# A change to a kernel

A Trainium2 kernel in Tile for eight cores. Each change is traced through the code before it is run; then its result is given, and at the end why.

## The inputs

From the reference program:

~~~python
D_MODEL = 2048
BATCH = 1
SEQ = 256
DEPTH = 2
N_A_LAYERS = DEPTH // 2
N_B_LAYERS = DEPTH - N_A_LAYERS
CONV_WIDTH = 31
CONV_DIM = D_MODEL
HEAD_DIM = 128
N_HEADS = D_MODEL // HEAD_DIM
ATTN_DIM = N_HEADS * HEAD_DIM
DILATED_GROUPS = ((128, 1), (512, 4), (2048, 16))
N_GROUPS = len(DILATED_GROUPS)
BLOCK = 128
N_BUCKETS = 32
MAX_EXACT = N_BUCKETS // 2
MAX_DISTANCE = 2048
EPS = 1e-6
kernel_name = "yoco_conformer_dilated_hybrid"
_drawn_inputs = setup_float32
def setup_float32(seed: int = 0) -> dict:
    key = jax.random.key(0)
    ks = jax.random.split(key, 16)
    f32 = jnp.float32
    D, E = D_MODEL, CONV_DIM
    nrm = lambda k, shape, scale: jax.random.normal(k, shape, f32) * scale
    return {
        "x": nrm(ks[0], (BATCH, SEQ, D), 1.0),
        "a_norm": 1.0 + nrm(ks[1], (N_A_LAYERS, D), 0.02),
        "a_w_in": nrm(ks[2], (N_A_LAYERS, D, 3 * E), D ** -0.5),
        "a_conv_w": nrm(ks[3], (N_A_LAYERS, CONV_WIDTH, E), CONV_WIDTH ** -0.5),
        "a_conv_b": nrm(ks[4], (N_A_LAYERS, E), 0.02),
        "a_ln_g": 1.0 + nrm(ks[5], (N_A_LAYERS, E), 0.02),
        "a_ln_b": nrm(ks[6], (N_A_LAYERS, E), 0.02),
        "a_w_out": nrm(ks[7], (N_A_LAYERS, E, D), E ** -0.5),
        "kv_norm": 1.0 + nrm(ks[8], (D,), 0.02),
        "w_kv": nrm(ks[9], (D, 2 * N_GROUPS * ATTN_DIM), D ** -0.5),
        "b_norm": 1.0 + nrm(ks[10], (N_B_LAYERS, D), 0.02),
        "b_w_in": nrm(ks[11], (N_B_LAYERS, D, (N_GROUPS + 1) * ATTN_DIM), D ** -0.5),
        "b_w_out": nrm(ks[12], (N_B_LAYERS, ATTN_DIM, D), ATTN_DIM ** -0.5),
        "rel_bias": nrm(ks[13], (N_BUCKETS, N_HEADS), 0.2),
        "final_norm": 1.0 + nrm(ks[14], (D,), 0.02),
    }
def setup_float32(seed=0):
    import zlib
    import numpy as np
    out = dict(_drawn_inputs(seed))
    spreads = {}
    factors = {'a_norm': 5.271,
     'a_conv_b': 3.67,
     'a_ln_g': 6.616,
     'a_ln_b': 7.917,
     'kv_norm': 8.0,
     'b_norm': 8.0,
     'rel_bias': 3.376,
     'final_norm': 2.785}
    for name, (base, spread) in spreads.items():
        noise = np.random.default_rng([zlib.crc32(name.encode()), seed]).standard_normal(out[name].shape)
        drawn = base * np.exp(spread * noise) if base else spread * noise
        out[name] = __import__('jax').numpy.asarray(drawn.astype(out[name].dtype))
    for name, factor in factors.items():
        out[name] = (out[name] * factor).astype(out[name].dtype)
    return out
def setup_inputs():
    return {k: jnp.asarray(v).astype(jnp.bfloat16) for k, v in setup_float32(0).items()}
~~~

## The kernel

This version passes the check below. Parts that the changes do not touch are left out, as marked.

~~~python
import math
import ml_dtypes
import numpy as np
from concourse import bass, mybir
BF = mybir.dt.bfloat16
HF = mybir.dt.float16
F32 = mybir.dt.float32
ACT = mybir.ActivationFunctionType
ALU = mybir.AluOpType
AX = mybir.AxisListType
ENG = mybir.EngineType
D = 2048
S = 256
KT = 16
TAPS = 31
PAD = TAPS - 1
EPS = 1e-6
HD = 128
NG = 3
NEG = -1.0e30
GROUP = [list(range(8))]
ALL = ("core_a", "core_b", "hbm")
# ... lines 23 to 35 left out
def _bucket(d):
    if d < 16:
        return d
    v = np.float32(math.log(d / 16.0) / math.log(2048 / 16) * 16)
    return min(16 + int(v), 31)
def _tables():
    onehot = np.zeros((32, 384), np.float32)
    mask = np.zeros((2, NG, 384), np.float32)
    for x in range(384):
        d = 255 - x
        if d >= 0:
            onehot[_bucket(d), x] = 1.0
        for g, (win, dil) in enumerate(((128, 1), (512, 4), (2048, 16))):
            ok = d >= 0 and d % dil == 0 and d // dil <= win // dil
            mask[:, g, x] = 0.0 if ok else NEG
    return onehot, mask
def kernel(tc, ins, outs):
# ... lines 53 to 57 left out
    with (
        tc.tile_pool(name="cst", bufs=1) as cst,
        tc.tile_pool(name="wts", bufs=8) as wts,
        tc.tile_pool(name="act", bufs=1) as sb,
        tc.tile_pool(name="tmp", bufs=2) as tmp,
        tc.tile_pool(name="drm", bufs=1, space=bass.MemoryType.DRAM) as drm,
        tc.tile_pool(name="ps", bufs=3, space=bass.MemoryType.PSUM) as ps,
        tc.tile_pool(name="psb", bufs=2, space=bass.MemoryType.PSUM) as psb,
        tc.tile_pool(name="pso", bufs=1, space=bass.MemoryType.PSUM) as pso,
    ):
        st_all = sb.tile([8, 2, 2, 256], BF, name="st_all")
        y_all = sb.tile([128, 2, 8, 2, 128], HF, name="y_all")
        ss_all = sb.tile([8, 2, 2, 128], BF, name="ss_all")
        xk_all = sb.tile([128, 2, 8, 2, 128], HF, name="xk_all")
        xb_all = sb.tile([128, 2, 8, 2, 128], HF, name="xb_all")
        o_all = y_all
        f_all = xk_all[:].rearrange("p h r c f -> p h r (c f)").bitcast(BF)
        fs_all = sb.tile([128, 2, 8, 2], F32, name="fs_all")
# ... lines 76 to 82 left out
        ):
            sems = list(cc.sems)
            def bcast(out_ap, in_ap, pattern):
                sem = sems.pop(0)
                inc = cc.remote_dma_broadcast_einops(out_ap, in_ap, remote_sem=sem, repeat=pattern)
                trig = cc.last_trigger
                cc.wait_inc(sem, inc, acquire=[out_ap])
                return trig
            def after(inst, dep):
                tc.add_manual_dep(
                    inst.ins,
                    dep.ins.name,
                    mybir.DependencyInfo(mybir.DependencyClass.Sync, mybir.DependencyReason.DATA),
                    reason="dma pacing",
                )
            g = nc.gpsimd
            rows = cst.tile([16, 128], BF, name="rows")
            rows_c = cst.tile([64, 128], BF, name="rows_c")
            pid = nc.sync.partition_id()
            x_d = ins["x"].rearrange("o (t p) d -> p (o t) d", p=128)
            xin = [tmp.tile([128, D], BF, tag="xs", bufs=3, name="xin%d" % h) for h in range(2)]
# ... lines 104 to 106 left out
            rows_p = cst.tile([16, 128], BF, name="rows_p")
            nc.vector.memset(rows_p[:], 0.0)
            def wload(name, view, parts=2, dep=None):
                t = wts.tile([128, KT, 256], BF, tag="w", name=name)
                v = view.rearrange("(k p) e -> p k e", p=128)
                n = KT // parts
                for i in range(parts):
                    di = nc.sync.dma_start(out=t[:, i * n:(i + 1) * n, :], in_=v[:, i * n:(i + 1) * n, :])
                    if dep is not None:
                        after(di, dep)
                return t
            def colsl(w, part):
                return w[:, bass.ds(pid * 256 + part * D, 256)]
            class Halves:
                def __init__(self, name, view):
                    self.t = wts.tile([128, KT, 256], BF, tag="w", name=name)
                    self.v = view.rearrange("(k p) e -> p k e", p=128)
                def __getitem__(self, i):
                    return self.t[i]
                def load(self, i, dep=None, parts=2):
                    n = KT // parts
                    di = nc.sync.dma_start(out=self.t[:, i * n:(i + 1) * n, :], in_=self.v[:, i * n:(i + 1) * n, :])
                    if dep is not None:
                        after(di, dep)
            a_w = ins["a_w_in"][0]
            w_b = Halves("w_b", colsl(a_w, 1))
            w_b.load(0, parts=4)
            nc.sync.dma_start(out=rows[0:16, :], in_=ins["a_norm"][0, :].rearrange("(k p) -> k p", p=128))
            nc.scalar.dma_start(out=rows_c[0:62, :], in_=ins["a_conv_w"][0].rearrange("i (c p) -> (i c) p", p=128))
            for i in range(1, 4):
                w_b.load(i, parts=4)
            w_a = wload("w_a", colsl(a_w, 0), 4)
            for i, nm in enumerate(("a_conv_b", "a_ln_g", "a_ln_b", "kv_norm", "b_norm")):
# ... lines 140 to 144 left out
            idb = cst.tile([128, 128], BF, name="idb")
# ... lines 146 to 149 left out
            idf = cst.tile([128, 128], F32, name="idf")
            g.tensor_copy(idf[:], idb[:])
            xr = sb.tile([128, 2, 256], BF, name="xr")
            nc.sync.dma_start(out=xr[:], in_=ins["x"][:, :, bass.ds(pid * 256, 256)].rearrange("o (t p) d -> p (o t) d", p=128))
            oh = cst.tile([32, 384], BF, name="oh")
            nc.sync.dma_start(out=oh[:], in_=oh_d[:, :])
            rb = cst.tile([32, 2], BF, name="rb")
            nc.sync.dma_start(out=rb[:], in_=ins["rel_bias"][:, :])
            mk = cst.tile([2 * NG, 384], F32, name="mk")
            nc.sync.dma_start(out=mk[:], in_=mask_d.rearrange("a b f -> (a b) f"))
            gf = cst.tile([128, 256], BF, name="gf")
            nc.sync.dma_start(out=gf[:], in_=ins["final_norm"][:].partition_broadcast(128))
            jrev = cst.tile([128, 128], BF, name="jrev")
            nc.sync.dma_start(out=jrev[:], in_=jrev_d[:, :])
            w_oa = wts.tile([128, KT, 256], BF, tag="w", name="w_oa")
            oa_v = ins["a_w_out"][0].rearrange("(k p) e -> p k e", p=128)
            nc.sync.dma_start(out=w_oa[:, 0:8, :], in_=oa_v[:, 0:8, :])
            w_kv = ins["w_kv"]
            w_v = [Halves("w_v%d" % i, colsl(w_kv, 2 * i + 1)) for i in range(NG)]
            idh = cst.tile([128, 128], HF, name="idh")
            g.tensor_copy(idh[:], idf[:])
            wz_t = cst.tile([128, 512], BF, name="wz_t")
            nc.vector.memset(wz_t[:], 0.0)
            epsb = cst.tile([128, 1], F32, name="epsb")
            nc.vector.memset(epsb[:], EPS)
            mean_c = cst.tile([128, 1], BF, name="mean_c")
            nc.vector.memset(mean_c[:], 1.0 / D)
            mean_h = cst.tile([128, 1], HF, name="mean_h")
            nc.vector.memset(mean_h[:], 1.0 / D)
            ones8 = cst.tile([8, 128], BF, name="ones8")
            nc.vector.memset(ones8[:], 1.0)
            onesb = cst.tile([128, 128], BF, name="onesb")
            nc.vector.memset(onesb[:], 1.0)
            sc_bc = sb.tile([128, 2, 256], F32, name="sc_bc")
            rbA = sb.tile([128, 2, 128], F32, name="rbA")
            sci_tok = sb.tile([128, 2], F32, name="sci_tok")
            pw = pso.tile([128, 512], F32, tag="po", name="pw")
            def warm(n, m):
                for i in range(n):
                    nc.tensor.matmul(pw[:, 0:m], wz_t[:, 0:128], wz_t[:, 0:m], start=True, stop=True)
            warm(8, 512)
            def rstd_from(out, ms, tmp_tile):
                nc.scalar.activation(tmp_tile, ms, ACT.Ln, bias=epsb[:], scale=1.0)
                nc.scalar.activation(out, tmp_tile, ACT.Exp, scale=-0.5)
            def sg1(e, in_, **kw):
                nc.scalar.activation(e, in_, ACT.Exp, scale=-1.0, **kw)
            def sg2(e):
                nc.vector.tensor_scalar(e, e, 1e18, 1.0, ALU.min, ALU.add)
            def sg3(e):
                nc.scalar.activation(e, e, ACT.Ln)
                nc.scalar.activation(e, e, ACT.Exp, scale=-1.0)
            def sigmoid(e, in_):
                sg1(e, in_)
                sg2(e)
                sg3(e)
            prm_a = cst.tile([128, 96], F32, name="prm_a")
            prm = cst.tile([128, 16], F32, name="prm")
            hT = sb.tile([128, 2, KT, 128], HF, tag="hT", name="hT")
            rss = []
            xss = []
            def x_sq(h, ssa, q, on_act, cs=None):
                cs = cs or slice(q * 512, (q + 1) * 512)
                sq = tmp.tile([128, 512], BF, tag="sqj%d" % on_act, name="sq")[:, 0:cs.stop - cs.start]
                if on_act:
                    nc.scalar.activation(sq, xin[h][:, cs], ACT.Square, scale=D ** -0.5, accum_out=ssa[:, q:q + 1])
                else:
                    nc.vector.scalar_tensor_tensor(
                        sq, xin[h][:, cs], 1.0 / D, xin[h][:, cs], ALU.mult, ALU.mult, accum_out=ssa[:, q:q + 1]
                    )
            def x_rs(h, ssa):
                ss = tmp.tile([128, 1], F32, tag="ss", name="ss")
                nc.vector.reduce_sum(ss[:], ssa[:], axis=AX.X)
                rs = tmp.tile([128, 1], F32, tag="rs", name="rs")
                rstd_from(rs[:], ss[:], ss[:])
                rss.append(rs)
                return rs
            def x_diag(rs):
                dd = tmp.tile([128, 2, 128], BF, tag="dd", name="dd")
                nc.vector.tensor_scalar(dd[:, 0, :], idf[:], rs[:], None, ALU.mult)
                nc.vector.scalar_tensor_tensor(dd[:, 1, :], idf[:], rs[:], dd[:, 0, :], ALU.mult, ALU.subtract)
                return dd
            def x_scale(h):
                rs = rss[h]
                sc = tmp.tile([128, 2], F32, tag="sc", name="sc")
                nc.vector.tensor_scalar(sc[:, 0:1], rs[:], 1.0, None, ALU.min)
                nc.vector.reciprocal(sc[:, 1:2], sc[:, 0:1])
                nc.vector.tensor_copy(sci_tok[:, h:h + 1], sc[:, 1:2])
            def x_xs(h, qs, on_act=()):
                xs, rs = xss[h], rss[h]
                for q in qs:
                    cs = slice(q * 512, (q + 1) * 512)
                    if q in on_act:
                        nc.scalar.mul(xs[:, cs], xin[h][:, cs], rs[:])
                    else:
                        nc.vector.tensor_scalar(xs[:, cs], xin[h][:, cs], rs[:], None, ALU.mult)
            def x_tr(h, qs, on_act=(), big=(), late=False):
                for q in qs:
                    if q in big:
                        pt = psb.tile([128, 4, 4, 128], HF, tag="big", name="pt")[:, 0]
                    else:
                        pt = ps.tile([128, 4, 128], HF, tag="pj", name="pt")
                    for j in range(4):
                        k = q * 4 + j
                        nc.tensor.transpose(pt[:, j, :], xss[h][:, k * 128:(k + 1) * 128], idh[:])
                    def ev(q=q, pt=pt):
                        if q in on_act:
                            for j in range(4):
                                k = q * 4 + j
                                nc.scalar.mul(hT[:, h, k, :], pt[:, j, :], prm_a[:, k:k + 1])
                        else:
                            nc.vector.tensor_tensor(
                                hT[:, h, q * 4:q * 4 + 4, :],
                                pt[:, 0:4, :],
                                prm_a[:, q * 4:q * 4 + 4].unsqueeze(2).to_broadcast([128, 4, 128]),
                                ALU.mult,
                            )
                    if late:
                        return ev
                    ev()
            dg = cst.tile([128, 2, TAPS, 128], BF, name="dg")
            pa = ps.tile([128, 512], BF, tag="pj", name="pa")
# ... lines 271 to 273 left out
            ssa0 = tmp.tile([128, 5], F32, tag="ssa0", bufs=1, name="ssa0")
# ... lines 275 to 282 left out
            xss.append(tmp.tile([128, D], HF, tag="xs", bufs=3, name="xs0"))
            x_xs(0, (0, 2, 1, 3), (2,))
            NGT = (TAPS - 1) // 2
            gs = cst.tile([128, NGT, 2], F32, name="gs")
# ... lines 287 to 292 left out
            dgs = cst.tile([128, 2, NGT, 128], HF, name="dgs")
            ssa1 = tmp.tile([128, 4], F32, tag="ssa", name="ssa")
            def pool_diag(out, src, n):
                g.affine_select(
                    out=out,
                    in_=src.unsqueeze(2).to_broadcast([128, n, 128]),
                    compare_op=ALU.is_equal,
                    fill=0.0,
                    base=0,
                    pattern=[[0, n], [-1, 128]],
                    channel_multiplier=1,
                )
            def dve_diag(k, n):
                nc.vector.tensor_tensor(
                    dgs[:, 0, k:k + n, :],
                    idb[:].unsqueeze(1).to_broadcast([128, n, 128]),
                    gs[:, k:k + n, 0:1].to_broadcast([128, n, 128]),
                    ALU.mult,
                )
# ... lines 312 to 315 left out
            def tr0(pool, tag, ks, n, groups):
                pt = pool.tile([128, n, 128], HF, tag=tag, name="pt")
# ... lines 318 to 339 left out
            u = sb.tile([128, 2, PAD + S], HF, name="u")
            nc.vector.memset(u[:, :, 0:PAD], 0.0)
            us = sb.tile([128, 2, (PAD + S) // 2], HF, name="us")
            nc.vector.memset(us[:, :, 0:PAD // 2], 0.0)
            dve_diag(3, 4)
            def newA():
                return ps.tile([128, 2, 128], F32, tag="pj", name="pA")
            def projA(p, w, h, ks=range(KT)):
                ks = list(ks)
                for k in ks:
                    for ct in range(2):
                        nc.tensor.matmul(
                            p[:, ct, :],
                            w[:, k, ct * 128:(ct + 1) * 128],
                            hT[:, h, k, :],
                            start=(k == 0 and ct == 0),
                            stop=(k == KT - 1 and ct == 1),
                        )
            def newE():
                return tmp.tile([128, 2, 128], F32, tag="eb", bufs=3, name="e")
            def u_mul(h, p, sg):
                for ct in range(2):
                    nc.vector.tensor_tensor(
                        u[:, ct, PAD + h * 128:PAD + (h + 1) * 128], p[ct][:, ct, :], sg[:, ct, :], ALU.mult
                    )
            c_sb = sb.tile([128, 2, 2, 128], HF, name="c_sb")
            csq = sb.tile([128, 2, 2, 128], BF, name="csq")
            trig = {}
            marks = {}
            cb = lambda ct: prm[:, 0 + ct:1 + ct]
            lg = lambda ct: prm[:, 2 + ct:3 + ct]
            lb = lambda ct: prm[:, 4 + ct:5 + ct]
            gk = lambda ct: prm[:, 6 + ct:7 + ct]
            gb = lambda ct: prm[:, 8 + ct:9 + ct]
            nlb = lambda ct: prm[:, 10 + ct:11 + ct]
            def params():
                pr = ps.tile([128, 512], BF, tag="pj", name="pr")
                nc.tensor.transpose(pr[:, 0:16], rows_p[:], idb[0:16, 0:16])
                nc.vector.tensor_copy(prm[:], pr[:, 0:16])
                nc.vector.tensor_scalar(prm[:, 10:12], prm[:, 4:6], -1.0, None, ALU.mult)
            def us_add(h):
                lo = (PAD + h * 128) // 2
                v = u[:].rearrange("p c (m t) -> p c m t", t=2)
                nc.vector.tensor_tensor(
                    us[:, :, lo:lo + 64], v[:, :, lo:lo + 64, 0], v[:, :, lo:lo + 64, 1], ALU.add
                )
            def conv(h, ct):
                p = ps.tile([128, 512], F32, tag="pj", name="pc")
                for i in range(TAPS):
                    nc.tensor.matmul(
                        p[:, 0:128],
                        dg[:, ct, i, :],
                        u[:, ct, h * 128 + i:h * 128 + i + 128],
                        start=(i == 0),
                        stop=(i == TAPS - 1),
                    )
                nc.vector.tensor_scalar(c_sb[:, h, ct, :], p[:, 0:128], cb(ct), None, ALU.add)
                nc.scalar.activation(csq[:, h, ct, :], p[:, 0:128], ACT.Square, bias=cb(ct))
            def conv2(h, ct, pool=ps, tag="pj"):
                p = ps.tile([128, 512], F32, tag="pj", name="pc")
                pC = pool.tile([128, 512], F32, tag=tag, name="pcs")
                v = u[:].rearrange("p c (m t) -> p c m t", t=2)
                b = h * 64
                for i in range(0, TAPS, 2):
                    nc.tensor.matmul(
                        p[:, 0:64],
                        dg[:, ct, i, :],
                        v[:, ct, b + i // 2:b + i // 2 + 64, 0],
                        start=(i == 0),
                        stop=(i == TAPS - 1),
                    )
                for i in range(1, TAPS, 2):
                    nc.tensor.matmul(
                        p[:, 64:129],
                        dg[:, ct, i, :],
                        v[:, ct, b + i // 2:b + i // 2 + 65, 1],
                        start=(i == 1),
                        stop=(i == TAPS - 2),
                    )
                for k in range(NGT + 1):
                    nc.tensor.matmul(
                        pC[:, 0:64],
                        dg[:, ct, 0, :] if k == 0 else dgs[:, ct, k - 1, :],
                        us[:, ct, b + k:b + k + 64],
                        start=(k == 0),
                        stop=(k == NGT),
                    )
                c2 = c_sb[:, h, ct, :].rearrange("p (m t) -> p m t", t=2)
                t = tmp.tile([128, 2, 65], F32, tag="ctmp", name="ctmp")
                nc.vector.tensor_copy(t[:, 1, :], p[:, 64:129])
                nc.vector.tensor_tensor(t[:, 0, 0:64], p[:, 0:64], t[:, 1, 1:65], ALU.add)
                nc.vector.scalar_tensor_tensor(c2[:, :, 0], p[:, 0:64], cb(ct), t[:, 1, 0:64], ALU.add, ALU.add)
                nc.vector.scalar_tensor_tensor(c2[:, :, 1], pC[:, 0:64], cb(ct), t[:, 0, 0:64], ALU.add, ALU.subtract)
                nc.scalar.activation(csq[:, h, ct, :], c_sb[:, h, ct, :], ACT.Square)
            def stats(h, mid=None):
                p = psb.tile([128, 1024], F32, tag="big", name="pst")
                for ct in range(2):
                    nc.tensor.matmul(p[0:1, 0:128], mean_h[:], c_sb[:, h, ct, :], start=(ct == 0), stop=(ct == 1))
                if mid is not None:
                    mid()
                for ct in range(2):
                    nc.tensor.matmul(p[0:1, 128:256], mean_c[:], csq[:, h, ct, :], start=(ct == 0), stop=(ct == 1))
                return p
            def hl(p, n, mark):
                st = tmp.tile([1, 2, n], BF, tag="st%d" % n, name="st")
                marks[mark] = nc.scalar.copy(st[:, 0, :], p[0:1, 0:n])
                nc.vector.tensor_tensor(st[:, 1, :], p[0:1, 0:n], st[:, 0, :], ALU.subtract)
                return st
            def stats_send(h, p):
                st = hl(p, 256, "e1%d" % h)
                trig["e1%d" % h] = bcast(
                    st_all[:, h].rearrange("p a f -> p (a f)"), st[:].rearrange("p a f -> p (a f)"), "R p f -> S (R p) f"
                )
            def ln_mm(h):
                p = pso.tile([128, 2, 128], F32, tag="po", name="pl")
                for i in range(2):
                    nc.tensor.matmul(
                        p[:].rearrange("p a b -> p (a b)"), ones8[:], st_all[:, h, i, :], start=(i == 0), stop=(i == 1)
                    )
                return p
            def ln_rs(h, p, mid=None):
                d = tmp.tile([128, 2, 128], F32, tag="d", name="d")
                va = tmp.tile([128, 128], F32, tag="va", name="va")
                nc.scalar.activation(va[:], p[:, 0, :], ACT.Square)
                nc.vector.tensor_tensor(va[:], p[:, 1, :], va[:], ALU.subtract)
                nc.vector.tensor_scalar(va[:], va[:], 0.0, None, ALU.max)
                if mid is not None:
                    mid()
                rstd_from(va[:], va[:], va[:])
                nc.vector.tensor_tensor(
                    d[:], c_sb[:, h, :, :], p[:, 0:1, :].to_broadcast([128, 2, 128]), ALU.subtract
                )
                return d, va
            def ln_x(h, d, va, e, mid=None):
                for ct in range(2):
                    nc.vector.scalar_tensor_tensor(d[:, ct, :], d[:, ct, :], lg(ct), va[:], ALU.mult, ALU.mult)
                    sg1(e[:, ct, :], d[:, ct, :], bias=nlb(ct))
                    if ct == 0 and mid is not None:
                        mid()
            def ez_den(e):
                nc.vector.tensor_scalar(e, e, 4.0e9, 1.0, ALU.min, ALU.add)
            def ln_y(h, d, e, ez, pz, mid=None):
                q = tmp.tile([128, 2, 128], F32, tag="q", name="q")
                y = tmp.tile([128, 2, 128], HF, tag="y", name="y")
                for ct in range(2):
                    ez_den(e[:, ct, :])
                    nc.vector.tensor_tensor(e[:, ct, :], e[:, ct, :], ez[:, ct, :], ALU.mult)
                    sg3(e[:, ct, :])
                for ct in range(2):
                    nc.vector.scalar_tensor_tensor(q[:, ct, :], d[:, ct, :], lb(ct), pz[:, ct, :], ALU.add, ALU.mult)
                if mid is not None:
                    mid()
                for ct in range(2):
                    yi = nc.vector.tensor_tensor(y[:, ct, :], q[:, ct, :], e[:, ct, :], ALU.mult)
                    marks.setdefault("e2%d" % h, yi)
                    trig["e2%d" % h] = bcast(y_all[:, h, :, ct, :], y[:, ct, :], "R p f -> S p R f")
            x1T = sb.tile([128, 2, S], F32, name="x1T")
            xres = sb.tile([128, 2, S], F32, name="xres")
            bsrc = sb.tile([128, 2, 2, 128], HF, name="bsrc")
            def prep_s(h, dd):
                p = psb.tile([128, 1024], F32, tag="big", name="psc")
                for i in range(2):
                    nc.tensor.matmul(p[:, 0:128], onesb[:], dd[:, i, :], start=(i == 0), stop=(i == 1))
                nc.scalar.copy(rbA[:, h, :], p[:, 0:128])
            def prep_c(h):
                x_scale(h)
                nc.vector.tensor_scalar(sc_bc[:, h, 0:128], rbA[:, h, :], 1.0, None, ALU.min)
                nc.vector.reciprocal(sc_bc[:, h, 128:256], sc_bc[:, h, 0:128])
            def prep_x():
                pt = psb.tile([128, 2, 2, 128], BF, tag="big", name="px")
                for h in range(2):
                    for ct in range(2):
                        nc.tensor.transpose(pt[:, ct, h, :], xr[:, h, ct * 128:(ct + 1) * 128], idb[:])
                nc.vector.tensor_copy(xres[:].rearrange("p c (h f) -> p c h f", h=2), pt[:])
            KORD = list(range(0, KT, 2)) + list(range(1, KT, 2))
            def outA(h, ct):
                p = ps.tile([128, 512], F32, tag="pj", name="pO")
                for k in KORD:
                    nc.tensor.matmul(
                        p[:, 0:128],
                        w_oa[:, k, ct * 128:(ct + 1) * 128],
                        y_all[:, h, k // 2, k % 2, :],
                        start=(k == KORD[0]),
                        stop=(k == KORD[-1]),
                    )
                return p
            def outA_ev(h, ct, p, sq):
                hs = slice(h * 128, (h + 1) * 128)
                ksrc = tmp.tile([128, 128], HF, tag="ksrc", name="ksrc")
                nc.vector.tensor_tensor(x1T[:, ct, hs], p[:, 0:128], xres[:, ct, hs], ALU.add)
                nc.vector.scalar_tensor_tensor(
                    ksrc[:], x1T[:, ct, hs], gk(ct), sc_bc[:, h, 0:128], ALU.mult, ALU.mult
                )
                trig["e3%d" % h] = bcast(xk_all[:, h, :, ct, :], ksrc[:], "R p f -> S p R f")
                nc.scalar.activation(sq[:, ct, :], x1T[:, ct, hs], ACT.Square)
                nc.vector.scalar_tensor_tensor(
                    bsrc[:, h, ct, :], x1T[:, ct, hs], gb(ct), sc_bc[:, h, 0:128], ALU.mult, ALU.mult
                )
            def e3b(h):
                trig["e3b%d" % h] = bcast(xb_all[:, h], bsrc[:, h], "R p c f -> S p R c f")
            def ssx(h, sq):
                p = psb.tile([128, 1024], F32, tag="big", name="pss")
                for ct in range(2):
                    nc.tensor.matmul(p[0:1, 0:128], mean_c[:], sq[:, ct, :], start=(ct == 0), stop=(ct == 1))
                st = hl(p, 128, "e3s%d" % h)
                trig["e3s%d" % h] = bcast(
                    ss_all[:, h].rearrange("p a f -> p (a f)"), st[:].rearrange("p a f -> p (a f)"), "R p f -> S (R p) f"
                )
            rbc = sb.tile([128, S], F32, name="rbc")
            rtok = sb.tile([128, 2], F32, name="rtok")
            def rstdB(h):
                p = pso.tile([128, 512], F32, tag="po", name="pr")
                for i in range(2):
                    nc.tensor.matmul(p[:, 0:128], ones8[:], ss_all[:, h, i, :], start=(i == 0), stop=False)
                for i in range(2):
                    nc.tensor.matmul(p[:, 128:129], ss_all[:, h, i, :], ones8[:, 0:1], start=False, stop=(i == 1))
                l1 = tmp.tile([128, 129], F32, tag="l1", name="l1")
                rstd_from(l1[:], p[:, 0:129], l1[:])
                nc.vector.tensor_tensor(rtok[:, h:h + 1], l1[:, 128:129], sci_tok[:, h:h + 1], ALU.mult)
                nc.vector.tensor_tensor(rbc[:, h * 128:(h + 1) * 128], l1[:, 0:128], sc_bc[:, h, 128:256], ALU.mult)
            v_sb = sb.tile([128, 2, NG, 256], BF, name="v_sb")
            def mmV(gi, h):
                p = ps.tile([128, 512], F32, tag="pj", name="pV")
                for k in KORD:
                    nc.tensor.matmul(
                        p[:, 0:256], xk_all[:, h, k // 2, k % 2, :], w_v[gi][:, k, :], start=(k == KORD[0]), stop=(k == KORD[-1])
                    )
                return p
            def evV(gi, h, p):
                nc.scalar.mul(v_sb[:, h, gi, :], p[:, 0:256], rtok[:, h:h + 1])
            def projT(w, src, hd):
                p = ps.tile([128, 512], F32, tag="pj", name="pT")
                for k in KORD:
                    nc.tensor.matmul(
                        p[:, 0:256],
                        w[:, k, hd * 128:(hd + 1) * 128],
                        src[:, :, k // 2, k % 2, :],
                        start=(k == KORD[0]),
                        stop=(k == KORD[-1]),
                    )
                return p
            brev = []
            def bias_rb():
                rb3 = cst.tile([32, 2, NG], BF, name="rb3")
                nc.vector.tensor_copy(rb3[:], rb[:].unsqueeze(2).to_broadcast([32, 2, NG]))
                return rb3
            def bias_mm(rb3):
                pb = psb.tile([128, 1024], F32, tag="big", name="pb")
                nc.tensor.matmul(pb[0:2 * NG, 0:384], rb3[:].rearrange("p a b -> p (a b)"), oh[:], start=True, stop=True)
                return pb
            def bias_row(pb):
                brow = cst.tile([2 * NG, 384], BF, name="brow")
                nc.vector.tensor_tensor(brow[:], mk[:], pb[0:2 * NG, 0:384], ALU.add)
                bd = drm.tile([2 * NG, 384], BF, name="bd")
                nc.sync.dma_start(out=bd[:], in_=brow[:])
                return bd
            def bias_load(bd, dep):
                bt = cst.tile([128, 2, NG, 256], BF, name="brev")
                src = bass.AP(bd[:].tensor, bd[:].offset, [[1, 128], [384, 6], [1, 256]])
                after(g.dma_start(out=bt[:].rearrange("p a b f -> p (a b) f"), in_=src), dep)
                brev.append(bt)
            def mmK(hd, h, p=None, ks=None):
                p = p or ps.tile([128, 512], F32, tag="pj", name="pK")
                for k in ks or KORD:
                    nc.tensor.matmul(
                        p[:, 0:128],
                        w_k[0][:, k, hd * 128:(hd + 1) * 128],
                        xk_all[:, h, k // 2, k % 2, :],
                        start=(k == KORD[0]),
                        stop=(k == KORD[-1]),
                    )
                return p
            def evK(hd, h, p):
                hs = slice(h * 128, (h + 1) * 128)
                nc.vector.tensor_tensor(kT[:, hd, 0, hs], p[:, 0:128], rbc[:, hs], ALU.mult)
            b_w = ins["b_w_in"][0]
            w_k = [None] * NG
            p_b0 = newA()
            projA(p_b0, w_b, 0, (0, 1, 2, 3, 4, 5, 6, 7, 12, 13, 14, 8, 9, 10, 11, 15))
            e_b0 = newE()
            sigmoid(e_b0[:], p_b0[:])
            dve_diag(7, 8)
            p_a0 = [newA() for ct in range(2)]
            for ks, cts in ((range(0, 12), None), (range(12, KT), (0,)), (range(12, KT), (1,))):
                for k in ks:
                    for ct in cts or (0, 1):
                        nc.tensor.matmul(
                            p_a0[ct][:, ct, :],
                            w_a[:, k, ct * 128:(ct + 1) * 128],
                            hT[:, 0, k, :],
                            start=(k == 0),
                            stop=(k == KT - 1),
                        )
            prep_s(0, dd0)
            u_mul(0, p_a0, e_b0)
            params()
            us_add(0)
            for q in range(4):
                x_sq(1, ssa1, q, 1 - q % 2)
            rs1 = x_rs(1, ssa1)
            conv2(0, 0)
            xss.append(tmp.tile([128, D], HF, tag="xs", bufs=3, name="xs1"))
            x_xs(1, (0, 1, 2, 3), (2,))
            conv(0, 1)
            rb3 = bias_rb()
            x_tr(1, (0,))
            ev1 = x_tr(1, (1,), (), (1,), late=True)
            p_z = newA()
            stats_send(0, stats(0, lambda: projA(p_z, w_z, 0, range(0, 2))))
            ev1()
            x_tr(1, (2,))
            w_v[0].load(0, marks["e10"])
            after(nc.sync.dma_start(out=w_oa[:, 8:16, :], in_=oa_v[:, 8:16, :]), marks["e10"])
            for w, i in ((w_v[0], 1), (w_v[1], 0), (w_v[1], 1)):
                w.load(i, marks["e10"])
            projA(p_z, w_z, 0, range(2, KT))
            e_z = newE()
            sg1(e_z[:], p_z[:])
            prep_c(0)
            pl = ln_mm(0)
            x_tr(1, (3,), (3,))
            p_b1 = newA()
            projA(p_b1, w_b, 1)
            d, va = ln_rs(0, pl)
            ez_den(e_z[:])
            e_b1 = newE()
            sg1(e_b1[:], p_b1[:])
            e_y = newE()
            ln_x(0, d, va, e_y)
            sg2(e_b1[:])
            sg3(e_b1[:])
            p_a1 = newA()
            projA(p_a1, w_a, 1)
            pb = bias_mm(rb3)
            ln_y(0, d, e_y, e_z, p_z, mid=lambda: (u_mul(1, (p_a1, p_a1), e_b1), us_add(1)))
            w_v[2].load(0, marks["e20"])
            w_v[2].load(1, marks["e20"])
            w_k[0] = Halves("w_k0", colsl(w_kv, 0))
            w_k[0].load(0, marks["e20"])
            prep_x()
            bd = bias_row(pb)
            conv2(1, 0)
            conv2(1, 1, pso, "po")
            dd1 = x_diag(rs1)
            sq0 = tmp.tile([128, 2, 128], BF, tag="sqx", name="sqx")
            p0 = outA(0, 0)
            ps1 = stats(1)
            p1 = outA(0, 1)
            stats_send(1, ps1)
            prep_s(1, dd1)
            outA_ev(0, 0, p0, sq0)
            outA_ev(0, 1, p1, sq0)
            e3b(0)
            p_z = newA()
            projA(p_z, w_z, 1, range(0, 8))
            ssx(0, sq0)
            pl = ln_mm(1)
            d, va = ln_rs(1, pl)
            w_k[0].load(1, marks["e3s0"])
            w_k[1] = Halves("w_k1", colsl(w_kv, 2))
            projA(p_z, w_z, 1, range(8, 16))
            e_y = newE()
            e_z = newE()
            sg1(e_z[:], p_z[:])
            ln_x(1, d, va, e_y)
            ez_den(e_z[:])
            ln_y(1, d, e_y, e_z, p_z)
            w_k[1].load(0, marks["e21"])
            w_k[1].load(1, marks["e21"])
            kqT = sb.tile([128, 2, 2, NG, S], HF, tag="hT", name="kqT")
            kT = kqT[:, 0]
            qT = kqT[:, 1]
            pv0 = mmV(0, 0)
            rstdB(0)
            prep_c(1)
            evV(0, 0, pv0)
            evV(1, 0, mmV(1, 0))
            p0 = mmK(0, 0)
            evK(0, 0, p0)
            p1 = mmK(1, 0, ks=KORD[0:6])
            sq1 = tmp.tile([128, 2, 128], BF, tag="sqx", name="sqx")
            outA_ev(1, 0, outA(1, 0), sq1)
            outA_ev(1, 1, outA(1, 1), sq1)
            pv2 = mmV(2, 0)
            e3b(1)
            ssx(1, sq1)
            evV(2, 0, pv2)
            mmK(1, 0, p1, KORD[6:16])
            evK(1, 0, p1)
            dep = trig["e31"]
            w_k[2] = wload("w_k2", colsl(w_kv, 4), dep=dep)
            w_q = [wload("w_q%d" % gi, colsl(b_w, gi), dep=dep) for gi in range(NG)]
            w_zb = wload("w_zb", colsl(b_w, NG), dep=dep)
            w_ob = wload("w_ob", ins["b_w_out"][0], dep=dep)
            bias_load(bd, dep)
            szB = sb.tile([128, 2, S], F32, name="szB")
            y2 = sb.tile([128, 2, 2, 128], HF, name="y2")
            def projK(gi, hd):
                p = projT(w_k[gi], xk_all, hd)
                nc.vector.tensor_tensor(kT[:, hd, gi, :], p[:, 0:256], rbc[:], ALU.mult)
            def proj_half(w, hd, t):
                p = ps.tile([128, 512], F32, tag="pj", name="pH")
                for k in KORD:
                    nc.tensor.matmul(
                        p[:, 0:128],
                        w[:, k, hd * 128:(hd + 1) * 128],
                        xb_all[:, t, k // 2, k % 2, :],
                        start=(k == KORD[0]),
                        stop=(k == KORD[-1]),
                    )
                return p
            def projQ(gi, hd, t):
                ts = slice(t * 128, (t + 1) * 128)
                p = proj_half(w_q[gi], hd, t)
                nc.vector.scalar_tensor_tensor(qT[:, hd, gi, ts], p[:, 0:128], HD ** -0.5, rbc[:, ts], ALU.mult, ALU.mult)
            def projZ(hd, t):
                return proj_half(w_zb, hd, t)
            def z1(t, p):
                zz = tmp.tile([128, 128], F32, tag="zz", name="zz")
                nc.vector.tensor_tensor(zz[:], p[:, 0:128], rbc[:, t * 128:(t + 1) * 128], ALU.mult)
                e = tmp.tile([128, 128], F32, tag="ez", name="ez")
                sg1(e[:], zz[:])
                return zz, e
            def z2(hd, t, zz, e):
                nc.vector.tensor_tensor(szB[:, hd, t * 128:(t + 1) * 128], zz[:], e[:], ALU.mult)
            def att_s(hd, t):
                n = 128 * (t + 1)
                s = psb.tile([128, 1024], F32, tag="big", name="s")
                ts = slice(t * 128, (t + 1) * 128)
                banks = [[0, 1], [2]] if t == 1 else [[0, 1, 2]]
                for gs in banks:
                    lo, hi = gs[0], gs[-1] + 1
                    nc.tensor.matmul(s[:, lo * n:hi * n], jrev[:], brev[0][:, hd, lo:hi, 256 - n:256], start=True, stop=False)
                    for gi in gs:
                        nc.tensor.matmul(
                            s[:, gi * n:(gi + 1) * n], qT[:, hd, gi, ts], kT[:, hd, gi, 0:n], start=False, stop=(gi == gs[-1])
                        )
                nm = tmp.tile([128, 1], F32, tag="nm", name="nm")
                nc.vector.reduce_max(nm[:], s[:, 0:NG * n], axis=AX.X, negate=True)
                return t, s, nm
            def att_e(t, s, nm):
                n = 128 * (t + 1) * NG
                pe = tmp.tile([128, 768], BF, tag="pe", name="pe")
                den = tmp.tile([128, 1], F32, tag="den", name="den")
                nc.scalar.activation(pe[:, 0:n], s[:, 0:n], ACT.Exp, bias=nm[:], accum_out=den[:])
                return pe, den
            def att_d(pe, den):
                rd = tmp.tile([128, 1], F32, tag="rd", name="rd")
                nc.vector.reciprocal(rd[:], den[:])
                dr = tmp.tile([128, 128], BF, tag="dr", name="dr")
                nc.vector.tensor_scalar(dr[:], idb[:], rd[:], None, ALU.mult)
                return pe, dr
            def att_tb(pe, dr, blocks, dst):
                for i, b in enumerate(blocks):
                    nc.tensor.matmul(
                        dst[:, i * 128:(i + 1) * 128], pe[:, b * 128:(b + 1) * 128], dr[:], start=True, stop=True
                    )
            def pts_tile(i):
                return tmp.tile([128, 384], BF, tag="pts%d" % i, name="pts")
            def att_o(hd, t, pts, po):
                nb = t + 1
                for b in range(NG * nb):
                    gi, kb = b // nb, b % nb
                    nc.tensor.matmul(
                        po[:, hd * 128:(hd + 1) * 128],
                        v_sb[:, kb, gi, hd * 128:(hd + 1) * 128],
                        pts[b // 3][:, (b % 3) * 128:(b % 3 + 1) * 128],
                        start=(b == 0),
                        stop=(b == NG * nb - 1),
                    )
            def att_y(hd, t, po):
                ts = slice(t * 128, (t + 1) * 128)
                nc.vector.tensor_tensor(y2[:, t, hd, :], po[:, hd * 128:(hd + 1) * 128], szB[:, hd, ts], ALU.mult)
            def send_y(hd, t):
                bcast(o_all[:, t, :, hd, :], y2[:, t, hd, :], "R p f -> S p R f")
            xhl = sb.tile([128, 2, 2, S], BF, name="xhl")
            g.tensor_copy(xhl[:, 0], x1T[:])
            g.tensor_tensor(xhl[:, 1], x1T[:], xhl[:, 0], ALU.subtract)
            def x1tok(h):
                for ct in range(2):
                    for i in range(2):
                        nc.tensor.matmul(
                            pf[h][ct][:, 0:128],
                            xhl[:, i, ct, h * 128:(h + 1) * 128],
                            idb[:],
                            start=(i == 0),
                            stop=False,
                        )
            p = mmV(0, 1)
            rstdB(1)
            evV(0, 1, p)
            for gi in (1, 2):
                evV(gi, 1, mmV(gi, 1))
            for hd in range(2):
# ... lines 834 to 836 left out
            def outB(h, hd):
                for ct in range(2):
                    for r in range(8):
                        nc.tensor.matmul(
                            pf[h][ct][:, 0:128],
                            o_all[:, h, r, hd, :],
                            w_ob[:, 2 * r + hd, ct * 128:(ct + 1) * 128],
                            start=False,
                            stop=(hd == 1 and r == 7),
                        )
            x2g = [[sb.tile([128, 128], BF, name="x2g%d%d" % (h, ct)) for ct in range(2)] for h in range(2)]
            fs = [sb.tile([128, 2], F32, name="fs%d" % h) for h in range(2)]
            def big():
                return psb.tile([128, 2, 512], F32, tag="big", name="ptp")
# ... lines 851 to 861 left out
            a10 = att_d(*a10)
            sg2(z00[1][:])
            z10 = z1(0, projZ(1, 0))
            sg3(z00[1][:])
            sg2(z10[1][:])
            projQ(0, 0, 1)
            pt0 = big()
# ... lines 869 to 873 left out
            nc.scalar.copy(t10[:], pt0[:, 1, 0:384])
            sg3(z10[1][:])
            z2(0, 0, *z00)
            projQ(1, 0, 1)
            projQ(2, 0, 1)
            z2(1, 0, *z10)
            po = pso.tile([128, 512], F32, tag="po", name="po0")
# ... lines 881 to 899 left out
            po = pso.tile([128, 512], F32, tag="po", name="po1")
            att_o(0, 1, t01, po)
            a11 = att_d(*a11)
            sg2(z01[1][:])
            sg3(z01[1][:])
            z11 = z1(1, projZ(1, 1))
            pf = [[ps.tile([128, 512], F32, tag="pj", name="pF%d" % i) for i in range(2)]]
            pf.append([ps.tile([128, 512], F32, tag="pj", name="pF2")])
# ... lines 908 to 914 left out
            nc.scalar.copy(t11[1][:], pt3[:, 0, 0:384])
            sg2(z11[1][:])
            sg3(z11[1][:])
            z2(0, 1, *z01)
            att_y(0, 1, po)
# ... lines 920 to 922 left out
            po1 = psb.tile([128, 1024], F32, tag="big", name="po1b")
# ... lines 924 to 927 left out
            pf[1].append(pso.tile([128, 512], F32, tag="po", name="pF3"))
# ... lines 929 to 932 left out
            jk = tmp.tile([128, 256], BF, tag="jk", name="jk")
            def fin_x(h, ct):
                cs = slice(ct * 128, (ct + 1) * 128)
                nc.vector.tensor_tensor(x2g[h][ct][:], pf[h][ct][:, 0:128], gf[:, cs], ALU.mult)
                bcast(f_hv[:, h, :, ct, :], x2g[h][ct][:], "R p f -> S p R f")
            def fin_sq(h, ct):
                cs = slice(ct * 128, (ct + 1) * 128)
                nc.scalar.activation(
                    jk[:, cs], pf[h][ct][:, 0:128], ACT.Square, scale=D ** -0.5, accum_out=fs[h][:, ct:ct + 1]
                )
            def fin_fs(h):
                bcast(fs_all[:, h], fs[h][:], "R p f -> S p R f")
            def fin_sum(h):
                sf = tmp.tile([128, 1], F32, tag="sf", name="sf")
                nc.vector.reduce_sum(sf[:], fs_all[:, h].rearrange("p r c -> p (r c)"), axis=AX.X)
                return sf
            def fin_rs(sf):
                rstd_from(sf[:], sf[:], sf[:])
            def fin_out(h, ot, sf, lo, hi):
                nc.vector.tensor_scalar(ot[:, lo:hi], f_all[:, h, lo:hi], sf[:], None, ALU.mult)
                nc.sync.dma_start(
                    out=o_d[:, h, lo * 256:hi * 256], in_=ot[:, lo:hi].rearrange("p r f -> p (r f)")
                )
            o_d = outs[0].rearrange("o (t p) d -> p (o t) d", p=128)
            ots = [tmp.tile([128, 8, 256], BF, tag="xs", bufs=3, name="ot") for h in range(2)]
# ... lines 958 to 976 left out
~~~

## The check

Each version is built for the chip and then run in the instruction-level simulator with its race detector on. The run must end, and the outputs must be finite and agree with the reference within bounds. A version can fail by a data race, a semaphore race, a deadlock, NaN or inf, wrong values, a read of memory that it has not written, or a refusal by the build. The simulator fills memory that was never written with NaN and refuses most reads of bytes that still belong to an earlier tile. Tile gives a tile its slot at its first write; tiles of one tag take their slots in the order in which the code first writes them, while other ready work may be reordered; a deadlock over slots is found when the kernel is built.

## Change 1, to the kernel above

~~~diff
--- before.py
+++ after.py
@@ -504,7 +504,8 @@
             def prep_c(h):
                 x_scale(h)
                 nc.vector.tensor_scalar(sc_bc[:, h, 0:128], rbA[:, h, :], 1.0, None, ALU.min)
-                nc.vector.reciprocal(sc_bc[:, h, 128:256], sc_bc[:, h, 0:128])
+                nc.scalar.activation(sc_bc[:, h, 128:256], sc_bc[:, h, 0:128], ACT.Ln)
+                nc.scalar.activation(sc_bc[:, h, 128:256], sc_bc[:, h, 128:256], ACT.Exp, scale=-1.0)
             def prep_x():
                 pt = psb.tile([128, 2, 2, 128], BF, tag="big", name="px")
                 for h in range(2):
@@ -641,6 +642,7 @@
             xss.append(tmp.tile([128, D], HF, tag="xs", bufs=3, name="xs1"))
             x_xs(1, (0, 1, 2, 3), (2,))
             conv(0, 1)
+            prep_c(0)
             rb3 = bias_rb()
             x_tr(1, (0,))
             ev1 = x_tr(1, (1,), (), (1,), late=True)
@@ -650,32 +652,36 @@
             x_tr(1, (2,))
             w_v[0].load(0, marks["e10"])
             after(nc.sync.dma_start(out=w_oa[:, 8:16, :], in_=oa_v[:, 8:16, :]), marks["e10"])
-            for w, i in ((w_v[0], 1), (w_v[1], 0), (w_v[1], 1)):
-                w.load(i, marks["e10"])
+            w_v[0].load(1, marks["e10"])
+            w_v[1].load(0, marks["e10"])
             projA(p_z, w_z, 0, range(2, KT))
             e_z = newE()
             sg1(e_z[:], p_z[:])
-            prep_c(0)
+            ev3 = x_tr(1, (3,), late=True)
             pl = ln_mm(0)
-            x_tr(1, (3,), (3,))
             p_b1 = newA()
-            projA(p_b1, w_b, 1)
+            projA(p_b1, w_b, 1, range(0, 12))
             d, va = ln_rs(0, pl)
+            ev3()
+            projA(p_b1, w_b, 1, range(12, KT))
             ez_den(e_z[:])
             e_b1 = newE()
-            sg1(e_b1[:], p_b1[:])
             e_y = newE()
             ln_x(0, d, va, e_y)
-            sg2(e_b1[:])
-            sg3(e_b1[:])
+            sg1(e_b1[:], p_b1[:])
             p_a1 = newA()
             projA(p_a1, w_a, 1)
             pb = bias_mm(rb3)
-            ln_y(0, d, e_y, e_z, p_z, mid=lambda: (u_mul(1, (p_a1, p_a1), e_b1), us_add(1)))
-            w_v[2].load(0, marks["e20"])
-            w_v[2].load(1, marks["e20"])
+            def b1_sig():
+                sg2(e_b1[:])
+                sg3(e_b1[:])
+            ln_y(0, d, e_y, e_z, p_z, mid=b1_sig)
+            u_mul(1, (p_a1, p_a1), e_b1)
+            us_add(1)
+            w_v[1].load(1, marks["e20"])
             w_k[0] = Halves("w_k0", colsl(w_kv, 0))
             w_k[0].load(0, marks["e20"])
+            w_k[0].load(1, marks["e20"])
             prep_x()
             bd = bias_row(pb)
             conv2(1, 0)
@@ -695,7 +701,7 @@
             ssx(0, sq0)
             pl = ln_mm(1)
             d, va = ln_rs(1, pl)
-            w_k[0].load(1, marks["e3s0"])
+            w_v[2].load(0, marks["e3s0"])
             w_k[1] = Halves("w_k1", colsl(w_kv, 2))
             projA(p_z, w_z, 1, range(8, 16))
             e_y = newE()
@@ -704,6 +710,7 @@
             ln_x(1, d, va, e_y)
             ez_den(e_z[:])
             ln_y(1, d, e_y, e_z, p_z)
+            w_v[2].load(1, marks["e21"])
             w_k[1].load(0, marks["e21"])
             w_k[1].load(1, marks["e21"])
             kqT = sb.tile([128, 2, 2, NG, S], HF, tag="hT", name="kqT")
~~~

### Trace

1. The hunks, in diff order.
 - `prep_c`: the DVE reciprocal into `sc_bc[:, h, 128:256]` becomes ACT Ln then Exp with scale -1. F32 SBUF, 128 columns.
 - `prep_c(0)` moves from after `sg1(e_z...)` to after `conv(0, 1)`.
 - Loads at mark `e10`: only `w_v[0]` half 1 and `w_v[1]` half 0 remain. Tag "w", 8 slots.
 - `x_tr(1, (3,), (3,))` becomes a late `ev3` with a DVE evacuation. `p_b1` is split into k 0..11 and k 12..15. Tag "pj", 3 banks.
 - `sg1(e_b1)` moves behind `ln_x(0)`; `sg2`/`sg3` become the `mid` of `ln_y(0)`; `u_mul(1)` and `us_add(1)` come after it. Tag "eb", 3 slots.
 - Loads at `e20`: `w_v[1]` half 1 and both halves of `w_k[0]`. `w_v[2]` half 0 goes to `e3s0`, half 1 to `e21`.

2. `prep_c` on ACT. The input is `min(rbA, 1.0)`. `rbA` is the broadcast sum of `dd0`, that is rstd of x, which is positive and near 1 for unit normal rows. Ln is therefore finite and near 0, and Exp of its negative is near 1. Is the in-place Exp ordered behind the Ln? Both touch the same `sc_bc` slice, a dependency tracked on that tile, so a semaphore orders them on ACT. Operands are F32 in SBUF with a partition extent of 128, legal for ACT.
 Does accuracy matter? `sc_bc[..., 128:256]` is read only in `rstdB`, as a factor of `rbc` for K and Q. The ScalarE activation page gives measured exp errors up to 165 ULP, about 2e-5 relative. K passes through fp16 anyway, so the error is well below rounding. V uses `sci_tok`, still from the DVE reciprocal. The mismatch between the two is not structural: each undoes the same min to within 1e-5 or so.

3. `prep_c(0)` earlier: who writes its inputs? `rbA[:, 0, :]` is written by `nc.scalar.copy(rbA[:, h, :], p[:, 0:128])` in `prep_s(0, dd0)`, placed before `u_mul(0, ...)`. `x_scale(0)` reads `rss[0]`. The "rs" tag has two buffers, and the printed allocations are `rs` for half 0 (in omitted lines, as `dd0` is) and `rs1`, so rs of half 0 is not displaced. The first reader of `sc_bc[:, 0, 0:128]` is `outA_ev(0, 0, ...)`, much later. Closed by that order.

4. `ev3 = x_tr(1, (3,), late=True)`. The loop has the single q = 3; it writes four transposes into a "pj" tile, defines `ev` with `q=q, pt=pt`, and returns it at `if late: return ev`. With `on_act=()` the closure takes the DVE branch: `hT[:, 1, 12:16, :]` from fp16 `pt[:, 0:4, :]` in PSUM times `prm_a[:, 12:16]` broadcast. One PSUM input, output in SBUF: legal, and the same shape as q = 0..2. The transposes write even runs of 128 fp16, aligned on words.

5. Is `hT` complete when read? `projA(p_b1, w_b, 1, range(0, 12))` reads k 0..11, written by q = 0 (directly), q = 1 (`ev1()`) and q = 2 (directly), all earlier in the code. `ev3()` then precedes `projA(p_b1, w_b, 1, range(12, KT))`. `projA(p_a1, w_a, 1)` reads all 16 after it. No slice is read before its writer.

6. Accumulation flags of `p_b1`. The first trip has k = 0, ct = 0 with start, which clears the bank's bits; at k = 0, ct = 1 there is no start, its bits are still clear and it overwrites disjoint columns. At k = 11 neither flag is set; at k = 12 neither; at k = 15, ct = 1 stop. Does anything with start hit that bank between the parts? Program order issues only DVE and ACT work there, and `pt`, `p_z` and `pl` are other tiles, which occupy other banks. The group survives.

7. Slots of "pj". Before the region `p_z` is live from the `mid` of `stats(0)`. The q = 2 tile is released by its direct evacuation. Then `pt3` and `p_b1` are first written: three live, `p_z`, `pt3`, `p_b1`. The next tile is `p_a1`; it needs one release, and `ev3` frees `pt3`. Does `ev3` wait for anything after `p_a1`? On DVE it follows `ln_rs(0, pl)`, which waits on `ln_mm(0)`, earlier on TensorE than either part of `p_b1`. `ln_mm(0)` waits for `st_all`, sent by `stats_send(0, ...)`, earlier again on every core. No cycle.
 Next come the two tiles of `conv2(1, 0)`: `p_b1` goes after `sg1(e_b1)`, `p_z` after the `q` products in `ln_y`, `p_a1` after `u_mul(1)`. None of those waits on `conv2`.

8. Slots of "eb". `e_b0` ended at `u_mul(0)`. First writes are now `e_z`, then `e_y` (in `ln_x`), then `e_b1`. Does `newE()` for `e_b1` standing before `e_y` matter? A slot is given at first write, and three live tiles fit three slots. `e_b1` is written by `sg1(e_b1[:], p_b1[:])` before `b1_sig` clamps it, and `sg3` inverts it before `u_mul(1)` reads it.
 "po" holds `pl`, read last by the subtraction in `ln_rs`, before `conv2(1, 1, pso, "po")`. "big" holds `pb` until `bias_row(pb)`, as `prep_x` takes the second bank and frees it by its copy.

9. `ln_y(0)` with `mid=b1_sig`. `mid()` runs with no arguments between the `q` products and the `y` products. `marks.setdefault("e20", yi)` is set inside, before the loads that name it. `us_add(1)` reads the columns `u_mul(1)` wrote and the earlier half; both precede `conv2(1, 0)`. `us[:, :, 79:143]` stays within 143 columns.

10. Weight halves, counted. `w_v[0]`: 0 and 1 at `e10`. `w_v[1]`: 0 at `e10`, 1 at `e20`. `w_k[0]`: 0 and 1 at `e20`. `w_v[2]`: 0 at `e3s0`, 1 at `e21`. `w_k[1]`: 0 and 1 at `e21`. Each half is loaded once, before `mmV(0, 0)`, `mmV(1, 0)`, `mmK(0, 0)` and `mmV(2, 0)`, all of which follow `w_k[1].load(1, ...)`.

11. Slots of "w". Named tiles are `w_b, w_a, w_z, w_oa, w_v0, w_v1`, now `w_k0`, then `w_v2`: eight (the first write of `w_z` is in an omitted line). `w_k1` needs a release; `w_b` was last read in the second part of `p_b1`, well before. `w_k2`, `w_q0`, `w_q1` take the slots of `w_a`, `w_z`, `w_oa`, whose readers precede. `w_q2`, `w_zb`, `w_ob` wait for the `w_v` tiles, last read in `mmV(gi, 1)`. Those need xk of half 1 from peers and nothing queued behind these loads on SP. `w_k0` and `w_v2` exchanging places leaves enough releases: seven for fifteen tiles.

12. Could the SP queue block on its own marks? Their order is `e10`, `e20`, the `bd` store, `e3s0`, `e21`. `e3s0` is the copy in `ssx(0)`, which needs `outA(0, *)`, hence `w_oa`, whose second half was queued at `e10`. `e21` needs `ln_mm(1)` and `w_z`. Neither reads `w_v[2]` or anything queued behind. `marks["e3s0"]` is set by `hl` before the call that reads it.

13. Weighing. No broadcast, semaphore count or received buffer changes, and the order of the broadcasts stays as printed. The riskiest new access is the read of `hT[:, 1, 12:16, :]` by the second part of `p_b1`, closed by `ev3()` standing before it, with the "pj" rotation closed by the same line. The swap of `w_v2` and `w_k0` is next and has releases to spare. The forecast is a pass.

Verdict before the run: it passes the check (chance of passing: 89 in 100).

### Result

The version passed the check.

## Why change 1 passed

A near version read memory that it had not written, or went out of bounds:

~~~text
concourse.bass_interp.WorkerFailure: Worker process crashed during simulation: 1 (exit code 1), 2 (exit code 1), 3 (exit code 1), 4 (exit code 1), 5 (exit code 1), 6 (exit code 1), 7 (exit code 1), 8 (exit code 1)
Worker 1 raised RuntimeError: Attempt to read data for sbuf tensor hT_212 (id: 44) accessed memory that's uninitialized
(The other workers' errors are in this exception's `raised`, and on stderr.)
~~~

From that version to this one:

~~~diff
--- before.py
+++ after.py
@@ -661,7 +661,8 @@
             pl = ln_mm(0)
             p_b1 = newA()
-            projA(p_b1, w_b, 1)
+            projA(p_b1, w_b, 1, range(0, 12))
             d, va = ln_rs(0, pl)
             ev3()
+            projA(p_b1, w_b, 1, range(12, KT))
             ez_den(e_z[:])
             e_b1 = newE()
~~~

The easiest place to break is the late evacuation of the last transposes. `ev3 = x_tr(1, (3,), late=True)` fills only the PSUM tile; `hT[:, 1, 12:16, :]` is written only when `ev3()` runs. `projA` reads `hT[:, h, k, :]` for every k it is given, so k 12 to 15 may stand only after that call. The passing version keeps this with `projA(p_b1, w_b, 1, range(0, 12))`, then `ev3()`, then `projA(p_b1, w_b, 1, range(12, KT))`. k 0 to 11 come from q = 0, `ev1()` and q = 2, all earlier.

The near version called `projA(p_b1, w_b, 1)` before `ev3()`. Its message is a read of uninitialized memory in `hT_212`. The message names neither slice nor reader; the two versions differ only in this call, and the repair moves only the reads of k 12 to 15 of half 1 behind `ev3()`, so those are the unwritten bytes.

The rule comes from the code and that message: dependencies follow the order in which the code writes accesses, so a read placed before its writer is not held for it. The split also keeps one accumulation group: start falls only at k = 0, ct = 0, and stop at k = 15, ct = 1. By the PSUM page, a matmul without `first_mm` adds where the bit is set, so the second part adds to the first.

On a chip. No chip run of this version is shown, and a pass in the simulator leaves that open.

The trace in hindsight. The forecast was right. Step 5 decided it, with step 6 for the accumulation group.

- Step 1: "only `w_v[0]` half 1 and `w_v[1]` half 0 remain" is false. `w_v[0].load(0, ...)` and `w_oa[:, 8:16, :]` also stay at `e10`, so four loads do.
- Step 2: "is read only in `rstdB`, as a factor of `rbc` for K and Q" is false. The new in-place Exp in `prep_c` also reads that slice, and `z1` multiplies the gate by `rbc` too.
- Step 3: "The first reader" being `outA_ev(0, 0, ...)` is false; `prep_c` itself reads `sc_bc[:, h, 0:128]` first.
- Step 8: "`prep_x` takes the second bank" is false; it takes the second "big" slot, sized for 1024 F32, two banks.
- Step 9: "and the earlier half" is false. `us_add(1)` reads `u` columns 158 to 285, all written by `u_mul(1)`.

Steps 3 and 11 rested partly on left-out lines. The pass settles the slot doubts of steps 7, 8 and 11 for the build.

To carry over. When an evacuation is deferred into a closure, list the slices it alone writes and check that every matmul reading them stands after the call, splitting the contraction range there while keeping a single start and a single stop.
